# A change to a kernel

A Trainium2 kernel in raw Bass for eight cores. Each change is traced through the code before it is run; then its result is given, and at the end why.

## The inputs

From the reference program:

~~~python
D_MODEL = 1024
BATCH = 4
SEQ = 4096
DEPTH = 1
HEAD_DIM_A = 64
N_HEADS_A = 8
WIDTH_A = N_HEADS_A * HEAD_DIM_A
DILATED_BRANCHES = ((128, 1), (512, 4), (2048, 16))
N_HEADS_B = 8
QK_NOPE_DIM = 64
QK_ROPE_DIM = 32
V_HEAD_DIM = 64
QK_HEAD_DIM_B = QK_NOPE_DIM + QK_ROPE_DIM
Q_LORA_RANK = 768
KV_LORA_RANK = 256
WIDTH_B = N_HEADS_B * V_HEAD_DIM
ROPE_THETA = 10000.0
MIX_WIDTH = WIDTH_A + WIDTH_B
D_FF = 4 * D_MODEL
REL_BUCKETS = 32
REL_MAX_DIST = 2048
Q_BLOCK = 128
EPS = 1e-6
IN_SPLITS = (WIDTH_A, WIDTH_A, WIDTH_A, Q_LORA_RANK, KV_LORA_RANK, QK_ROPE_DIM)
IN_WIDTH = sum(IN_SPLITS)
def setup_inputs(seed: int = 0) -> dict:
    key = jax.random.key(seed)
    ks = jax.random.split(key, 20)
    f32 = jnp.float32
    def nrm(k, shape, fan_in):
        return jax.random.normal(k, shape, f32) * (fan_in ** -0.5)
    def gain(k, n):
        return 1.0 + 0.05 * jax.random.normal(k, (n,), f32)
    x = jax.random.normal(ks[0], (BATCH, SEQ, D_MODEL), f32)
    offset = jax.random.randint(ks[1], (BATCH, 1), 0, 1024, dtype=jnp.int32)
    positions = jnp.arange(SEQ, dtype=jnp.int32)[None, :] + offset
    return {
        "x": x,
        "positions": positions,
        "norm_mix_g": gain(ks[2], D_MODEL),
        "w_in": nrm(ks[3], (D_MODEL, IN_WIDTH), D_MODEL),
        "qnorm_a_g": gain(ks[4], HEAD_DIM_A),
        "knorm_a_g": gain(ks[5], HEAD_DIM_A),
        "rel_bias": 0.5 * jax.random.normal(ks[6], (REL_BUCKETS, N_HEADS_A), f32),
        "cq_norm_g": gain(ks[7], Q_LORA_RANK),
        "ckv_norm_g": gain(ks[8], KV_LORA_RANK),
        "w_uq": nrm(ks[9], (Q_LORA_RANK, N_HEADS_B * QK_HEAD_DIM_B), Q_LORA_RANK),
        "w_ukv": nrm(ks[10], (KV_LORA_RANK, N_HEADS_B * (QK_NOPE_DIM + V_HEAD_DIM)), KV_LORA_RANK),
        "qnorm_b_g": gain(ks[11], QK_HEAD_DIM_B),
        "knorm_b_g": gain(ks[12], QK_HEAD_DIM_B),
        "w_o": nrm(ks[13], (MIX_WIDTH, D_MODEL), MIX_WIDTH),
        "norm_ffn_g": gain(ks[14], D_MODEL),
        "w_ff1": nrm(ks[15], (D_MODEL, D_FF), D_MODEL),
        "w_ff2": nrm(ks[16], (D_FF, D_MODEL), D_FF),
    }
~~~

## The kernel

This version passes the check below. Parts that the changes do not touch are left out, as marked.

~~~python
import math
import contextlib
import numpy as np
import concourse.bass as bass
import concourse.mybir as mybir
from concourse.bass_utils import run_bass_kernel_spmd
F32 = mybir.dt.float32
BF16 = mybir.dt.bfloat16
I32 = mybir.dt.int32
AF = mybir.ActivationFunctionType
ALU = mybir.AluOpType
AXX = mybir.AxisListType.X
S = 4096
D = 1024
NOWN = 2048
EPS = 1e-6
LU = 2304
# ... lines 18 to 24 left out
class Arena:
# ... lines 26 to 34 left out
    def b16(self, n, parts=128):
        off = self.alloc(2 * n)
        return self.ap[0:parts, off // 2: off // 2 + n]
    def f32(self, n, parts=128, dt=F32):
        off = self.alloc(4 * n)
        return self.ap[0:parts, off // 2: off // 2 + 2 * n].bitcast(dt)
# ... lines 41 to 44 left out
    def wait_ge(self, sem, value):
        if value > self.known.get(id(sem), 0):
            self.known[id(sem)] = value
            self.e.wait_ge(sem, value)
def r3(ap, b):
    return ap.rearrange("p (a b) -> p a b", b=b)
class Order:
# ... lines 52 to 57 left out
    def add(self, *step):
        self.steps.append(step)
# ... lines 60 to 71 left out
    def later(self, slots, fn):
        self.due.append((self.slot + slots, fn))
# ... lines 74 to 84 left out
            self.turn()
    def cut(self):
# ... lines 87 to 99 stand in the diff
        return [lambda: x(0), lambda: x(1), lambda: (tr(0), x(2)), lambda: (tr(1), x(3)), lambda: tr(2), lambda: tr(3)]
    def normed(tag, s, t):
        b, u = O.ring("P", PB)
# ... lines 103 to 105 left out
        def stats():
            O.add("st", tag, s, t, b, u, n, O.use(6), O.nth("stg"))
        O.later(2, stats)
    def ck(s, j):
        b, u = O.ring("P", PB)
# ... lines 111 to 161 left out
    def slots(s):
        M = s // 2
# ... lines 164 to 176 left out
        out += [lambda j=j: vb(s, j) for j in range(4)]
        if own:
# ... lines 179 to 184 stand in the diff
    for s in range(8):
        main = slots(s)
# ... lines 187 to 197 left out
def units_a(M):
    out = []
    for i in range(max(0, 4 * M - 8), 4 * M + 4):
        for other in (0, 1):
            if other and i < 4 * M - 7:
                continue
            i0, i1 = max(i, 4 * M), min(i + 8 - other, 4 * M + 3) + 1
            out.append((8 * (i // 4) + 4 * other + i % 4, i0 - 4 * M, i1 - 4 * M, 2 * (i0 - i) + other))
    first = [v for v in out if v[0] == 8 * M]
# ... lines 207 to 213 left out
def order_attention(O, kind, tiles, lag):
    groups = []
    for load, M, h, units in tiles:
        f = O.nth("f")
        for k, unit in enumerate(units):
            groups.append((load, M, h, f, unit, k == 0, k == len(units) - 1))
    g0 = O.so_far("g")
    def score(k):
        load, M, h, f, unit, first, last = groups[k]
        g = O.nth("g")
        if first:
            O.add("ld", load + 1)
        O.add("S", kind, g, load, M, h, unit, first)
    def value(k):
        load, M, h, f, unit, first, last = groups[k]
# ... lines 229 to 240 stand in the diff
            if kind == "a":
                O.add("ma", g0 + k, load, unit)
            elif unit[2]:
                O.add("mb", g0 + k, O.nth("mb"), unit)
        if k >= lag:
            value(k - lag)
        O.turn()
    return O.cut()
def order_ffn(O):
    for i in range(16 + 3):
        if i < 16:
            for half in range(2):
                b, u = O.ring("wo", PB)
                O.add("wo", i, half, b, u)
# ... lines 255 to 268 left out
def build_program():
    nc = bass.Bass("TRN2", target_bir_lowering=False)
    def din(name, shape, dt=F32):
        return nc.dram_tensor(name, list(shape), dt, kind="ExternalInput").ap()
    def scratch(name, shape, dt=BF16):
        return nc.dram_tensor(name, list(shape), dt, kind="Internal").ap()
    xr = din("xr", [S, D])
# ... lines 276 to 291 left out
    out_d = nc.dram_tensor("out", [NOWN, D], F32, kind="ExternalOutput").ap()
    uscr = scratch("uscr", [8, 128, LU])
# ... lines 294 to 300 left out
    h1_d = scratch("h1_d", [NOWN, D], F32)
    rd_d = scratch("rd_d", [32, 1024], F32)
    O = Order()
# ... lines 304 to 311 stand in the diff
        arena_t = es.enter_context(nc.sbuf_tensor("arena", [128, ARENA_BYTES // 2], BF16))
        pairT = [es.enter_context(nc.psum_tensor(f"pp{i}", [128, 1024], F32)) for i in range(4)]
        def sem(name):
            return es.enter_context(nc.semaphore(name))
        pairs = [p[:] for p in pairT]
        ps = [pairs[b // 2][:, (b % 2) * 512:(b % 2) * 512 + 512] for b in range(8)]
        full = [sem(f"full{b}") for b in range(8)]
        free = [sem(f"free{b}") for b in range(8)]
        bar = sem("phase_end")
        con_sp, con_gp, con_ms = sem("con_sp"), sem("con_gp"), sem("con_ms")
        w_ck, w_ka, w_cq, w_ukv_in, w_va, w_uq_in, w_qa = (sem(n) for n in (
            "w_ck", "w_ka", "w_cq", "w_ukv_in", "w_va", "w_uq_in", "w_qa"))
# ... lines 324 to 330 stand in the diff
        ck_ss, ck_ln, ck_rs, kr_raw = sem("ck_ss"), sem("ck_ln"), sem("ck_rs"), sem("kr_raw")
        kr_tmp, kr_rot, krs_out = sem("kr_tmp"), sem("kr_rot"), sem("krs_out")
        stat_free = sem("stat_free")
        kb_sq, kst_done, ssk_ln, rk_done = sem("kb_sq"), sem("kst_done"), sem("ssk_ln"), sem("rk_done")
        va_out = [sem(f"va_out{i}") for i in range(2)]
        vb_out = [sem(f"vb_out{i}") for i in range(2)]
        va_one, vb_one = sem("va_one"), sem("vb_one")
        cq_sq, cqs_done, rq_ln, rq_done = sem("cq_sq"), sem("cqs_done"), sem("rq_ln"), sem("rq_done")
        q_sq, q_tmp, q_rope, q_red, q_ln, q_rs, q_n, qb_out = (sem(n) for n in (
# ... lines 340 to 352 stand in the diff
        o_out = [sem(f"o_out{i}") for i in range(2)]
        A = Arena(arena_t, ARENA_BYTES)
        ident, onesblk, tri = A.b16(128), A.b16(128), A.b16(128)
        gcols = A.f32(32)
        ones1 = A.b16(1)
        gkn, seen = A.f32(1), A.f32(32)
        rkB3 = r3(A.f32(256), 8)
        small = A.f32(16)
        base = A.top
        Wck3 = r3(A.b16(8 * 288), 288)
        Wka3, Wva3, Wqa3 = (r3(A.b16(8 * 512), 512) for _ in range(3))
# ... lines 364 to 370 stand in the diff
        lnv = A.f32(512)
        rstd = [A.f32(512) for _ in range(2)]
# ... lines 373 to 375 left out
        junk_c, junk_r = A.b16(256), A.f32(32)
        ckt3 = r3(A.b16(4 * 256), 256)
        ckT3 = r3(A.b16(2 * 512), 512)
        krw3, krt3 = r3(A.f32(128), 32), r3(A.f32(128), 32)
        krm3 = r3(A.f32(128), 32)
        krr3 = r3(A.b16(128), 32)
        krs = A.b16(512)
        sqk = [A.b16(512) for _ in range(2)]
# ... lines 384 to 386 left out
        VbS = [A.b16(8 * 4 * 65).rearrange("p (h n d) -> p h n d", h=8, n=4, d=65) for _ in range(2)]
        cq3, sqc3 = r3(A.b16(6 * 512), 512), r3(A.b16(6 * 512), 512)
# ... lines 389 to 395 left out
        qn3 = [r3(A.b16(768), 96) for _ in range(2)]
        QbS3 = r3(A.b16(8 * 512, parts=96), 512)
        grow = A.f32(64)
        invf_row = A.f32(16)
        end_p = A.top
# ... lines 401 to 408 stand in the diff
        sin_tm, cos_tm = st.f32(512), st.f32(512)
        pti, ptf = st.f32(32, dt=I32), st.f32(32)
        assert st.top <= trig_end
        A.top = base
        mixA3 = r3(A.b16(4 * 2048), 2048)
        mixB3 = r3(A.b16(4 * 2048), 2048)
        mix_end = A.top
        W13 = r3(A.b16(8 * 4096), 4096)
        Wo = A.b16(8 * 1024)
        Wo3 = r3(Wo, 1024)
        w1_end = A.top
        KV = []
# ... lines 421 to 427 stand in the diff
        rcp = [A.f32(8) for _ in range(2)]
        PA = []
        A.top = mix_end
        for i in range(2):
            PA.append(dict(TT=r3(A.b16(2 * NTT), NTT), K=A.b16(S), Q=A.b16(NOWN), V=r3(A.b16(32 * 130), 130)))
        assert A.top <= w1_end
        A.top = w1_end
        W2lo3, W2hi3 = r3(A.b16(24 * 1024), 1024), r3(Wo, 1024)
        hnT4 = A.b16(4 * 8 * 512).rearrange("p (c k t) -> p c k t", c=4, k=8, t=512)
# ... lines 437 to 442 stand in the diff
        def pe_p(q, e):
            for t in plan_p:
                k = t[0]
                if k == "tt":
                    _, h, n, b, u = t
                    w = min(512, LU - n * 512)
# ... lines 449 to 453 left out
                elif k == "tr":
                    _, n, b, u = t
                    q.wait_ge(con_gp, 48)
                    q.wait_ge(xs_done, n + 1)
                    q.wait_ge(free[b], u)
                    pst = ps[b].bitcast(BF16)
                    for kk in range(8):
                        mm = e.transpose(pst[:, kk * 128:(kk + 1) * 128], xs_p[n % 2][:, kk * 128:(kk + 1) * 128], ident)
                    mm.then_inc(full[b], 1)
                elif k == "ck":
# ... lines 464 to 467 left out
                    for kk in range(8):
                        mm = e.matmul(ps[b][:, 0:288], lhsT=xnT3[s % 2][:, kk, j * 128:(j + 1) * 128], rhs=Wck3[:, kk, :],
                                      start=(kk == 0), stop=(kk == 7))
                    mm.then_inc(full[b], 1)
                elif k == "pj":
# ... lines 473 to 477 left out
                    W = Wka3 if tag == "ka" else Wqa3
                    for kk in range(8):
                        mm = e.matmul(ps[b], lhsT=W[:, kk, ft * 128:(ft + 1) * 128], rhs=xnT3[s % 2][:, kk, :],
# ... lines 481 to 488 left out
                elif k == "va":
# ... lines 490 to 492 left out
                    for kk in range(8):
                        mm = e.matmul(ps[b], lhsT=xnT3[s % 2][:, kk, j * 128:(j + 1) * 128], rhs=Wva3[:, kk, :],
                                      start=(kk == 0), stop=(kk == 7))
                    mm.then_inc(full[b], 1)
                elif k == "cq":
# ... lines 498 to 500 left out
                    for kk in range(8):
                        mm = e.matmul(ps[b], lhsT=Wcq3[:, kk, ft * 128:(ft + 1) * 128], rhs=xnT3[0][:, kk, :],
                                      start=(kk == 0), stop=(kk == 7))
                    mm.then_inc(full[b], 1)
                elif k == "ctr":
# ... lines 506 to 510 left out
                    for kk in range(2):
                        for j in range(4):
                            mm = e.transpose(pst[:, kk * 512 + j * 128:kk * 512 + (j + 1) * 128],
                                             ckt3[:, j, kk * 128:(kk + 1) * 128], ident)
                    mm.then_inc(full[b], 1)
                elif k == "krt":
# ... lines 517 to 520 left out
                    for j in range(4):
                        mm = e.transpose(pst[0:32, j * 128:(j + 1) * 128], krr3[:, j, :], ident)
                    mm.then_inc(full[b], 1)
                elif k == "kb":
# ... lines 525 to 528 left out
                    for kk in range(2):
                        mm = e.matmul(ps[b], lhsT=Wuk3[:, kk, ft * 128:(ft + 1) * 128], rhs=ckT3[:, kk, :],
                                      start=(kk == 0), stop=(kk == 1))
                    mm.then_inc(full[b], 1)
                elif k == "kst":
# ... lines 534 to 537 left out
                    for j in range(4):
                        mm = e.matmul(ps[7][:, j * 8 + 2 * ft:j * 8 + 2 * ft + 2], lhsT=sqk[n % 2][:, j * 128:(j + 1) * 128],
                                      rhs=onesblk[:, 0:128:64], start=True, stop=True)
                    mm.then_inc(kst_done, 1)
                elif k == "cqs":
# ... lines 543 to 545 left out
                    for j in range(4):
                        for ft in range(6):
                            mm = e.matmul(ps[7][:, j:j + 1], lhsT=sqc3[:, ft, j * 128:(j + 1) * 128], rhs=ones1,
                                          start=(ft == 0), stop=(ft == 5))
                    mm.then_inc(cqs_done, 1)
                elif k == "vb":
                    _, s, j, b, u = t
                    q.wait_ge(free[b], u)
                    for kk in range(2):
                        mm = e.matmul(ps[b], lhsT=ckT3[:, kk, j * 128:(j + 1) * 128], rhs=Wuv3[:, kk, :],
                                      start=(kk == 0), stop=(kk == 1))
                    mm.then_inc(full[b], 1)
                elif k == "qb":
# ... lines 559 to 562 left out
                    for b, u, c0, c1 in ((b1, u1, 0, 480), (b2, u2, 480, 768)):
                        q.wait_ge(free[b], u)
                        for kk in range(6):
                            mm = e.matmul(ps[b][:, 0:c1 - c0], lhsT=cq3[:, kk, j * 128:(j + 1) * 128],
                                          rhs=Wuq3[:, kk, c0:c1], start=(kk == 0), stop=(kk == 5))
                        mm.then_inc(full[b], 1)
                elif k == "qtr":
# ... lines 570 to 574 left out
                    for h in range(8):
                        mm = e.transpose(pst[0:96, h * 128:(h + 1) * 128], qn3[w % 2][:, h, :], ident)
                    mm.then_inc(full[b], 1)
        def pe_attention(q, e, plan):
            for t in plan:
                k = t[0]
                if k == "S":
# ... lines 582 to 621 stand in the diff
                                          rhs=pf[:, lo * 128:hi * 128], start=first, stop=stop)
                    mm.then_inc(pv_done, 1)
        def pe_c(q, e):
            for t in plan_c:
                k = t[0]
                if k == "wo":
                    _, i, half, b, u = t
                    q.wait_ge(wo_in, 32)
                    q.wait_ge(free[b], u)
                    for f in range(8):
                        mixed = (mixA3 if f < 4 else mixB3)[:, f % 4, i * 128:(i + 1) * 128]
                        mm = e.matmul(ps[b], lhsT=mixed, rhs=Wo3[:, f, half * 512:(half + 1) * 512],
                                      start=(f == 0), stop=(f == 7))
                    mm.then_inc(full[b], 1)
                elif k == "htr":
                    _, i, b, u = t
                    q.wait_ge(hs_done, i + 1)
                    q.wait_ge(free[b], u)
                    pst = ps[b].bitcast(BF16)
                    for kk in range(8):
                        mm = e.transpose(pst[:, kk * 128:(kk + 1) * 128], xs_c[i % 2][:, kk * 128:(kk + 1) * 128], ident)
                    mm.then_inc(full[b], 1)
                elif k == "up":
# ... lines 645 to 649 left out
                    for kk in range(8):
                        mm = e.matmul(ps[b], lhsT=W13[:, kk, f * 128:(f + 1) * 128], rhs=hnT4[:, c, kk, :],
                                      start=(kk == 0), stop=(kk == 7))
                    mm.then_inc(full[b], 1)
                elif k == "dn":
                    _, c, j, half, b, u = t
                    q.wait_ge(free[b], u)
                    for f in range(32):
# ... lines 658 to 660 left out
                        mm = e.matmul(ps[b], lhsT=hid3[:, f, j * 128:(j + 1) * 128],
                                      rhs=(W2lo3[:, f, :] if f < 24 else W2hi3[:, f - 24, :])[:, half * 512:(half + 1) * 512],
                                      start=(f == 0), stop=(f == 31))
                    mm.then_inc(full[b], 1)
        def act_p(q, e):
# ... lines 666 to 670 left out
            for t in plan_p:
                k = t[0]
                if k == "tt" and t[2] % 2 == 1:
                    _, h, n, b, u = t
                    q.wait_ge(full[b], u + 1)
                    if h >= 2:
                        q.wait_ge(ust_out[h % 2], 16 * (h // 2))
# ... lines 678 to 688 stand in the diff
                    q.wait_ge(x_ss, n + 1)
                    e.activation(out=ln, in_=ss, func=AF.Ln, scale=1.0 / 1024.0, bias=EPS).then_inc(x_ln, 1)
                    q.wait_ge(x_ln, n + 1)
                    e.activation(out=rs, in_=ln, func=AF.Exp, scale=-0.5).then_inc(x_rs, 1)
                elif k == "sq":
# ... lines 694 to 697 left out
                    e.activation(out=sq_p[n % 2], in_=ps[b], func=AF.Square).then_inc(sq_done, 1)
                elif k == "st":
# ... lines 700 to 707 left out
                elif k == "ck":
# ... lines 709 to 712 left out
                    e.activation(out=junk_c, in_=ps[b][:, 0:256], func=AF.Square, accum_out=ssc[:, n:n + 1]).then_inc(ck_ss, 1)
                    e.activation(out=junk_r, in_=ps[b][:, 256:288], func=AF.Square, accum_out=ssr[:, n:n + 1]).then_inc(ck_ss, 1)
# ... lines 715 to 740 left out
                elif k == "cq":
# ... lines 742 to 745 left out
                    e.activation(out=sqc3[:, ft, :], in_=ps[b], func=AF.Square).then_inc(cq_sq, 1)
# ... lines 747 to 769 left out
        def act_attention(q, e, plan):
            for t in plan:
# ... lines 772 to 787 stand in the diff
                if t[0] == "hx":
                    i = t[1]
                    ss, ln, rs = (small[:, 4 * (i % 2) + v:4 * (i % 2) + v + 1] for v in range(3))
                    q.wait_ge(free[wo_bank[i, 1][0]], wo_bank[i, 1][1] + 1)
# ... lines 792 to 798 stand in the diff
                    e.activation(out=rs, in_=ln, func=AF.Exp, scale=-0.5).then_inc(h_rs, 1)
                elif t[0] == "up":
# ... lines 801 to 807 left out
        def dve_trig(q, e):
            at = [0]
            def done(i):
# ... lines 811 to 832 left out
        def dve_p(q, e):
# ... lines 834 to 853 left out
            for t in plan_p:
# ... lines 855 to 898 left out
                elif k == "ctr":
# ... lines 900 to 904 left out
                    for kk in range(2):
                        half = e.tensor_scalar(out=ckT3[:, kk, :], in0=pst[:, kk * 512:(kk + 1) * 512],
# ... lines 907 to 937 left out
                elif k == "qn":
# ... lines 939 to 943 left out
                    e.tensor_tensor(out=qn3[w % 2], in0=qf3[w % 3], in1=rqh.unsqueeze(2).to_broadcast([128, 8, 96]),
                                    op=ALU.mult).then_inc(q_n, 1)
# ... lines 946 to 950 left out
        def dve_attention(q, e, plan):
            for t in plan:
                k = t[0]
                if k == "ma":
                    _, g, load, unit = t
                    n, i0, i1, dist = unit
                    ni = i1 - i0
                    q.wait_ge(e_done, g + 1)
# ... lines 959 to 976 stand in the diff
            for t in plan_c:
                k = t[0]
# ... lines 979 to 986 stand in the diff
                    c, j = i // 4, i % 4
                    q.wait_ge(full[b], u + 1)
                    g3 = gcols[:, G_FFN:G_FFN + 8].unsqueeze(2).to_broadcast([128, 8, 128])
                    e.tensor_tensor(out=hnT4[:, c, :, j * 128:(j + 1) * 128], in0=r3(ps[b].bitcast(BF16), 128), in1=g3,
                                    op=ALU.mult).then_inc(free[b], 1)
                elif k == "up":
# ... lines 993 to 1000 left out
                    e.tensor_tensor(out=hid3[:, f, :], in0=rl[n % 2], in1=rl[n % 2], op=ALU.mult).then_inc(hid_done, 1)
                elif k == "dn":
                    _, c, j, half, b, u = t
# ... lines 1004 to 1006 left out
                    hs = h1t[n % 2][:, half * 512:(half + 1) * 512]
                    e.tensor_tensor(out=hs, in0=ps[b], in1=hs, op=ALU.add).then_inc(free[b], 1)
        def gp_p(q, e):
# ... lines 1010 to 1012 left out
            def w_cols(W3, c0, c1, done):
                e.dma_start(out=W3, in_=w_in[:, c0:c1].rearrange("(k p) c -> p k c", p=128)).then_inc(done, 16)
# ... lines 1015 to 1024 left out
            q.wait_ge(con_sp, 80)
            for t in plan_p:
                k = t[0]
# ... lines 1028 to 1034 stand in the diff
                    n0 = 4 * s
                    q.wait_ge(tab_done, 23)
                    q.wait_ge(kr_raw, n0 + 4)
# ... lines 1038 to 1040 left out
                    e.tensor_tensor(out=krm3, in0=krw3, in1=CAk3[:, n0:n0 + 4, :], op=ALU.mult).then_inc(kr_tmp, 1)
                    e.tensor_tensor(out=krt3[:, :, 0:16], in0=krw3[:, :, 16:32], in1=SBk3[:, n0:n0 + 4, 0:16],
                                    op=ALU.mult).then_inc(kr_tmp, 1)
                    e.tensor_tensor(out=krt3[:, :, 16:32], in0=krw3[:, :, 0:16], in1=SBk3[:, n0:n0 + 4, 16:32],
                                    op=ALU.mult).then_inc(kr_tmp, 1)
# ... lines 1046 to 1059 left out
                elif k == "qb":
# ... lines 1061 to 1066 left out
                    e.tensor_tensor(out=qsq3[w % 2], in0=qf, in1=qf, op=ALU.mult).then_inc(q_sq, 1)
# ... lines 1068 to 1071 left out
                    e.tensor_tensor(out=qm3, in0=qf[:, :, 64:96], in1=ca, op=ALU.mult).then_inc(q_tmp, 1)
                    e.tensor_tensor(out=qt3[:, :, 0:16], in0=qf[:, :, 80:96], in1=sa, op=ALU.mult).then_inc(q_tmp, 1)
                    e.tensor_tensor(out=qt3[:, :, 16:32], in0=qf[:, :, 64:80], in1=sb, op=ALU.mult).then_inc(q_tmp, 1)
                    q.wait_ge(q_tmp, 3 * w + 3)
                    q.wait_ge(q_sq, w + 1)
                    e.tensor_tensor(out=qf[:, :, 64:96], in0=qm3, in1=qt3, op=ALU.add).then_inc(q_rope, 1)
            q.wait_ge(con_gp, 48)
# ... lines 1079 to 1087 stand in the diff
                if kind == "a":
                    dst = mixA3[half * 64:half * 64 + 64, h, M * 512:(M + 1) * 512]
                else:
                    dst = mixB3[(h % 2) * 64:(h % 2) * 64 + 64, h // 2, M * 1024 + half * 512:M * 1024 + (half + 1) * 512]
                q.wait_ge(fm_done, 2 * f + half)
                e.tensor_tensor(out=dst, in0=osb[f % 3][0:64, hc], in1=rbc[f % 2][:, hc], op=ALU.mult).then_inc(fm_done, 1)
# ... lines 1094 to 1100 stand in the diff
                            in_=w_o[:, g * 512:(g + 1) * 512].rearrange("(k p) c -> p k c", p=128)).then_inc(wo_in, 16)
# ... lines 1102 to 1135 stand in the diff
            for dst, src in ((pti, postm_d), (invf_row, invf_d), (gcols, gcols_d), (grow, grow_d)):
                e.dma_start(out=dst, in_=src).then_inc(con_sp, 16)
# ... lines 1138 to 1147 stand in the diff
                        q.wait_ge(free[bb], uu + 1)
                    e.dma_start(out=uscr[h], in_=ust[h % 2]).then_inc(ust_out[h % 2], 16)
                elif k == "st":
# ... lines 1151 to 1188 left out
        def load_tile(q, e, load):
            d = ld_in[load % 2]
            if load < 4:
                P = PA[load % 2]
                e.dma_start(out=P["Q"], in_=qa_d[load]).then_inc(d, 16)
                e.dma_start(out=P["K"], in_=ka_d[load]).then_inc(d, 16)
                for hd in range(2):
                    h = 2 * load + hd
                    e.dma_start(out=P["TT"][:, hd, :],
                                in_=bass.AP(uscr.tensor, h * 128 * LU + 127, [[LU - 1, 128], [1, NTT]])).then_inc(d, 16)
                e.dma_start(out=P["V"], in_=va_d[load]).then_inc(d, 16)
            else:
                M, h = (load - 4) // 8, (load - 4) % 8
                P = KV[load % 2]
                nb = 16 * (M + 1)
                r0 = (h % 2) * 64
                e.dma_start(out=P["Q"], in_=qb_d[h][:, M * 1024:(M + 1) * 1024]).then_inc(d, 16)
                e.dma_start(out=P["K"][0:64, 0:nb * 128], in_=kb_d[h // 2][r0:r0 + 64, 0:nb * 128]).then_inc(d, 16)
                e.dma_start(out=P["K"][64:96, 0:nb * 128], in_=kr_d[:, 0:nb * 128]).then_inc(d, 16)
                e.dma_start(out=P["V"][:, 0:nb, :], in_=vb_d[h][:, 0:nb, :]).then_inc(d, 16)
        def sp_attention(q, e, plan, loads):
            for t in plan:
                k = t[0]
                if k == "ld" and t[1] in loads:
                    load = t[1]
                    if load in (2, 3) or load >= 6:
                        q.wait_ge(pv_done, load_end[load - 2] + 1)
                    if load not in loaded:
                        loaded.add(load)
                        load_tile(q, e, load)
                elif k == "oc":
# ... lines 1220 to 1226 stand in the diff
                    e.dma_start(out=rd_d[f].rearrange("(p c) -> p c", c=8), in_=rcp[f % 2]).then_inc(rd_out, 16)
                    q.wait_ge(rd_out, 16 * (f + 1))
                    q.wait_ge(fm_done, 2 * (f - 1))
                    e.dma_start(out=rbc[f % 2], in_=bass.AP(rd_d.tensor, f * 1024, [[0, 64], [1, 1024]])).then_inc(rb_bc[f % 2], 16)
        loaded = set()
        def sp_a(q, e):
            loaded.add(0)
            load_tile(q, e, 0)
            sp_attention(q, e, plan_a, (1, 2, 3, 4))
        def sp_b(q, e):
            sp_attention(q, e, plan_b, tuple(range(5, 20)))
        def sp_c(q, e):
            for t in plan_c:
# ... lines 1240 to 1261 stand in the diff
                elif k == "os":
                    _, c, j = t
                    n = 4 * c + j
                    for half in range(2):
                        q.wait_ge(free[dn_bank[c, j, half][0]], dn_bank[c, j, half][1] + 1)
                    e.dma_start(out=out_d[n * 128:(n + 1) * 128, :], in_=h1t[n % 2]).then_inc(o_out[n % 2], 16)
# ... lines 1268 to 1270 left out
        every = plan_p + plan_a + plan_b + plan_c
        xT_bank = {t[1]: t[2:4] for t in every if t[0] == "tr"}
        cq_bank = {t[1:3]: t[3:5] for t in every if t[0] == "cq"}
        st_use = {t[6]: t[7] for t in every if t[0] == "st"}
# ... lines 1275 to 1336 left out
    mult = ((oc <= 128).astype(np.float32) + ((oc % 4 == 0) & (oc <= 512)).astype(np.float32)
            + ((oc % 16 == 0) & (oc <= 2048)).astype(np.float32))
    oh = np.zeros((32, LU), np.float32)
    oh[t5_bucket(oc), x] = mult * valid
    tri = (np.arange(128)[None, :] >= np.arange(128)[:, None]).astype(np.float32)
# ... lines 1342 to 1344 left out
    for M in range(4):
# ... lines 1346 to 1366 left out
    oh, tri = static_consts()
# ... lines 1368 to 1381 left out
        m.update(xr=np.concatenate([zx if k < 0 else xb[k] for k in order]),
                 pos_tm=np.ascontiguousarray(np.stack([zp if k < 0 else pb[k] for k in order], axis=1)),
                 seen=np.ascontiguousarray(np.tile(np.array([k >= 0 for k in order], f32)[None, :], (128, 1))))
# ... lines 1385 to 1401 left out
~~~

## The check

Each version is built for the chip and then run in the instruction-level simulator with its race detector on. The run must end, and the outputs must be finite and agree with the reference within bounds. A version can fail by a data race, a semaphore race, a deadlock, NaN or inf, wrong values, a read of memory that it has not written, or a refusal by the build. The simulator fills memory that was never written with NaN and refuses most reads of bytes that still belong to an earlier tile. The race detector takes semaphore waits and drains, with what follows from them, as order. Queue order serves between TensorE's matmuls and transposes, except in the row-tile case below; on another engine it does not order a compute instruction's write after an earlier compute instruction's read, whatever the distance. It also counts as data races, when nothing orders them, two engines on one PSUM bank and 32-partition quadrant, reads included; two matmuls from different row tiles of one tiling mode into one bank and quadrant; and two Pool instructions in which different Q7 cores both read or both write the same 16 partitions, the cores being counted from each operand's start partition. A wait on an engine's compute instruction covers its earlier compute instructions. Most reads of SBUF or PSUM bytes last written under another tensor's name are refused, padding included.

## Change 1, to the kernel above

~~~diff
--- before.py
+++ after.py
@@ -87,13 +87,18 @@
         self.settle()
         done, self.steps = self.steps, []
         return done
+SP3 = (0, 1, 3)
 PB = (0, 1, 2, 3)
 TB = (4, 5)
 def order_proj(O):
+    def norm_and_next(n):
+        O.add("xn", n)
+        if n + 5 < 32:
+            O.add("xl", n + 5)
     def rows(s):
         def x(j):
             O.add("x", 4 * s + j)
-            O.later(2, lambda: O.add("xn", 4 * s + j))
+            O.later(2, lambda: norm_and_next(4 * s + j))
         def tr(j):
             b, u = O.ring("T", TB)
             O.add("tr", 4 * s + j, b, u)
@@ -179,6 +184,8 @@
             for j in range(4):
                 out += [lambda j=j: qb(M, j), lambda j=j: normed("qa", s, j)]
         return out
+    for n in range(5):
+        O.add("xl", n)
     for fn in rows(0):
         fn()
         O.turn()
@@ -229,12 +236,13 @@
         O.add("PV", kind, g0 + k, load, M, h, f, unit, first, last, O.so_far("mb"))
         if last:
             O.add("oc", kind, f, g0 + k)
-            O.later(4, lambda: O.add("rc", f))
-            O.later(8, lambda: O.add("fm", kind, f, M, h))
+            O.later(10, lambda: O.add("rc", f))
+            O.later(18, lambda: O.add("fm", kind, f, M, h))
     score(0)
+    score(1)
     for k in range(len(groups) + lag):
-        if k + 1 < len(groups):
-            score(k + 1)
+        if k + 2 < len(groups):
+            score(k + 2)
         if k < len(groups):
             load, M, h, f, unit, first, last = groups[k]
             O.add("E", kind, g0 + k, h, unit)
@@ -304,8 +312,8 @@
     plan_p = order_proj(O)
     tiles_a = [(4 * 0 + p, M, p, units_a(M)) for p in range(4) for M in range(4)]
     tiles_b = [(4 + 8 * M + h, M, h, units_b(M)) for M in range(2) for h in range(8)]
-    plan_a = order_attention(O, "a", tiles_a, 2)
-    plan_b = order_attention(O, "b", tiles_b, 2)
+    plan_a = order_attention(O, "a", tiles_a, 3)
+    plan_b = order_attention(O, "b", tiles_b, 3)
     plan_c = order_ffn(O)
     NSTG = 6
     with contextlib.ExitStack() as es:
@@ -324,7 +332,7 @@
         rb_in, oh_in, rb_exp, eb_done = sem("rb_in"), sem("oh_in"), sem("rb_exp"), sem("eb_done")
         ust_out, tt_dve, tt_act = [sem(f"ust_out{i}") for i in range(2)], sem("tt_dve"), sem("tt_act")
         prep, trig_done, tab_done = sem("prep"), sem("trig_done"), sem("tab_done")
-        x_in = [sem(f"x_in{i}") for i in range(3)]
+        x_in = [sem(f"x_in{i}") for i in range(5)]
         x_ss, x_ln, x_rs, xs_done = sem("x_ss"), sem("x_ln"), sem("x_rs"), sem("xs_done")
         sq_done, rs_done = sem("sq_done"), sem("rs_done")
         stg_out = [sem(f"stg_out{i}") for i in range(NSTG)]
@@ -340,13 +348,13 @@
             "q_sq", "q_tmp", "q_rope", "q_red", "q_ln", "q_rs", "q_n", "qb_out"))
         ld_in = [sem(f"ld_in{i}") for i in range(2)]
         s_full, e_done, ma_done, mb_done, pv_done = sem("s_full"), sem("e_done"), sem("ma_done"), sem("mb_done"), sem("pv_done")
-        oc_done, den_in, rc_done, rd_out, fm_done = sem("oc_done"), sem("den_in"), sem("rc_done"), sem("rd_out"), sem("fm_done")
+        oc_done, den_in, rc_done, rd_out, fm_done = sem("oc_done"), [sem(f"den_in{i}") for i in range(2)], sem("rc_done"), sem("rd_out"), sem("fm_done")
         rb_bc = [sem(f"rb_bc{i}") for i in range(2)]
         w1_in = [sem(f"w1_in{g}") for g in range(8)]
         w2_in = [sem(f"w2_in{g}") for g in range(8)]
         wo_in = sem("wo_in")
-        hx_in = [sem(f"hx_in{i}") for i in range(2)]
-        hs_out = [sem(f"hs_out{i}") for i in range(2)]
+        hx_in = [sem(f"hx_in{i}") for i in range(6)]
+        hs_out = [sem(f"hs_out{i}") for i in range(6)]
         h_ss, h_ln, h_rs, hs_done = sem("h_ss"), sem("h_ln"), sem("h_rs"), sem("hs_done")
         hid_done = sem("hid_done")
         ho_in = [sem(f"ho_in{i}") for i in range(2)]
@@ -364,7 +372,7 @@
         Wcq3 = r3(A.b16(8 * 768), 768)
         Wuk3, Wuv3 = r3(A.b16(2 * 512), 512), r3(A.b16(2 * 512), 512)
         Wuq3 = r3(A.b16(6 * 768), 768)
-        xbuf = [A.f32(1024) for _ in range(3)]
+        xbuf = [A.f32(1024) for _ in range(5)]
         xs_p = [A.b16(1024) for _ in range(2)]
         xnT3 = [r3(A.b16(8 * 512), 512) for _ in range(2)]
         sq_p = [A.b16(512) for _ in range(2)]
@@ -401,8 +409,8 @@
         st = Arena(arena_t, ARENA_BYTES)
         st.top = end_p
         relb, eb = st.f32(8, parts=32), st.b16(8 * 128, parts=32)
+        ust = [st.b16(LU) for _ in range(2)]
         oh = st.b16(LU, parts=32)
-        ust = [st.b16(LU) for _ in range(2)]
         st.top = trig_at
         ang, nf, rr, tt_ = st.f32(512), st.f32(512), st.f32(512), st.f32(512)
         posi = tt_.bitcast(I32)
@@ -421,7 +429,7 @@
         for i in range(2):
             KV.append(dict(K=A.b16(S, parts=96), Q=A.b16(1024, parts=96),
                            V=r3(A.b16(32 * 65), 65)))
-        pb3 = [r3(A.b16(1024), 512) for _ in range(4)]
+        pb3 = [r3(A.b16(1024), 512) for _ in range(6)]
         osb = [A.f32(1024, parts=65) for _ in range(3)]
         rbc = [A.f32(1024, parts=64) for _ in range(2)]
         den = [A.f32(8) for _ in range(2)]
@@ -437,6 +445,8 @@
         xs_c = [A.b16(1024) for _ in range(2)]
         h1t = [A.f32(1024) for _ in range(2)]
         rl = [t.bitcast(F32) for t in xs_c]
+        late = W2lo3[:, 16:24, :].rearrange("p a b -> p (a b)").bitcast(F32)
+        wt = h1t + [late[:, i * 1024:(i + 1) * 1024] for i in range(4)]
         A.top = base
         hid3 = r3(A.b16(32 * 512), 512)
         assert A.top <= mix_end
@@ -582,40 +592,40 @@
                     _, kind, g, load, M, h, unit, first = t
                     if first:
                         q.wait_ge(ld_in[load % 2], ld_need[load])
-                    q.wait_ge(e_done, g - 1)
+                    q.wait_ge(e_done, g - 2)
                     if kind == "a":
                         n, i0, i1, _ = unit
                         P = PA[load % 2]
                         for hd in range(2):
                             rows = slice(hd * 64, hd * 64 + 64)
-                            mm = e.matmul(pairs[g % 2][:, hd * 512 + i0 * 128:hd * 512 + i1 * 128],
+                            mm = e.matmul(pairs[SP3[g % 3]][:, hd * 512 + i0 * 128:hd * 512 + i1 * 128],
                                           lhsT=P["K"][rows, n * 128:(n + 1) * 128],
                                           rhs=P["Q"][rows, M * 512 + i0 * 128:M * 512 + i1 * 128], start=True, stop=True)
                     else:
                         n, i0, _ = unit
                         P = KV[load % 2]
                         for lo, hi in halves(i0):
-                            mm = e.matmul(pairs[g % 2][:, lo * 128:hi * 128], lhsT=P["K"][:, n * 128:(n + 1) * 128],
+                            mm = e.matmul(pairs[SP3[g % 3]][:, lo * 128:hi * 128], lhsT=P["K"][:, n * 128:(n + 1) * 128],
                                           rhs=P["Q"][:, lo * 128:hi * 128], start=True, stop=True)
                     mm.then_inc(s_full, 1)
                 elif k == "PV":
                     _, kind, g, load, M, h, f, unit, first, last, masks = t
                     if first:
-                        q.wait_ge(oc_done, f - 1)
-                    ot = pairs[2 + f % 2]
+                        q.wait_ge(oc_done, f)
+                    ot = pairs[2]
                     if kind == "a":
                         q.wait_ge(ma_done, g + 1)
                         n, i0, i1, _ = unit
                         for hd in range(2):
                             mm = e.matmul(ot[0:65, hd * 512 + i0 * 128:hd * 512 + i1 * 128],
                                           lhsT=PA[load % 2]["V"][:, n, hd * 65:(hd + 1) * 65],
-                                          rhs=pb3[g % 4][:, hd, i0 * 128:i1 * 128], start=first, stop=last)
+                                          rhs=pb3[g % 6][:, hd, i0 * 128:i1 * 128], start=first, stop=last)
                     else:
                         q.wait_ge(e_done, g + 1)
                         n, i0, _ = unit
                         if unit[2]:
                             q.wait_ge(mb_done, mask_of[g] + 1)
-                        pf = pb3[g % 4].rearrange("p a b -> p (a b)")
+                        pf = pb3[g % 6].rearrange("p a b -> p (a b)")
                         for lo, hi in halves(i0):
                             stop = last or (lo < 4 and n == lo_last[M])
                             mm = e.matmul(ot[0:65, lo * 128:hi * 128], lhsT=KV[load % 2]["V"][:, n, :],
@@ -678,11 +688,11 @@
                     e.activation(out=ust[h % 2][:, n * 512:(n + 1) * 512], in_=ps[b], func=AF.Copy).then_inc(free[b], 1)
                 elif k == "x":
                     n = t[1]
-                    q.wait_ge(x_in[n % 3], 16 * (n // 3 + 1))
+                    q.wait_ge(x_in[n % 5], 16 * (n // 5 + 1))
                     if n >= 2:
                         q.wait_ge(full[xT_bank[n - 2][0]], xT_bank[n - 2][1] + 1)
                     q.wait_ge(xs_done, n - 1)
-                    e.activation(out=xs_p[n % 2], in_=xbuf[n % 3], func=AF.Square, accum_out=small[:, 4 * (n % 2):4 * (n % 2) + 1]).then_inc(x_ss, 1)
+                    e.activation(out=xs_p[n % 2], in_=xbuf[n % 5], func=AF.Square, accum_out=small[:, 4 * (n % 2):4 * (n % 2) + 1]).then_inc(x_ss, 1)
                 elif k == "xn":
                     n = t[1]
                     ss, ln, rs = (small[:, 4 * (n % 2) + i:4 * (n % 2) + i + 1] for i in range(3))
@@ -772,16 +782,16 @@
                 if t[0] == "E":
                     _, kind, g, h, unit = t
                     q.wait_ge(s_full, g + 1)
-                    q.wait_ge(pv_done, g - 3)
+                    q.wait_ge(pv_done, g - 5)
                     if kind == "a":
                         n, i0, i1, _ = unit
                         cols = slice(i0 * 128, i1 * 128)
-                        e.activation(out=pb3[g % 4][:, :, cols], in_=r3(pairs[g % 2], 512)[:, :, cols],
+                        e.activation(out=pb3[g % 6][:, :, cols], in_=r3(pairs[SP3[g % 3]], 512)[:, :, cols],
                                      func=AF.Exp, scale=SCALE_A).then_inc(e_done, 1)
                     else:
                         n, i0, _ = unit
-                        pf = pb3[g % 4].rearrange("p a b -> p (a b)")
-                        e.activation(out=pf[:, i0 * 128:1024], in_=pairs[g % 2][:, i0 * 128:1024],
+                        pf = pb3[g % 6].rearrange("p a b -> p (a b)")
+                        e.activation(out=pf[:, i0 * 128:1024], in_=pairs[SP3[g % 3]][:, i0 * 128:1024],
                                      func=AF.Exp, scale=rkB3[:, n, h:h + 1]).then_inc(e_done, 1)
         def act_c(q, e):
             for t in plan_c:
@@ -792,7 +802,7 @@
                     if i >= 2:
                         q.wait_ge(full[htr_bank[i - 2][0]], htr_bank[i - 2][1] + 1)
                         q.wait_ge(hs_done, i - 1)
-                    e.activation(out=xs_c[i % 2], in_=h1t[i % 2], func=AF.Square, accum_out=ss).then_inc(h_ss, 1)
+                    e.activation(out=xs_c[i % 2], in_=wt[i % 6], func=AF.Square, accum_out=ss).then_inc(h_ss, 1)
                     q.wait_ge(h_ss, i + 1)
                     e.activation(out=ln, in_=ss, func=AF.Ln, scale=1.0 / 1024.0, bias=EPS).then_inc(h_ln, 1)
                     q.wait_ge(h_ln, i + 1)
@@ -959,18 +969,25 @@
                     q.wait_ge(ld_in[load % 2], ld_need[load])
                     t0 = PA[load % 2]["TT"][:, 0, dist * 128:dist * 128 + 128]
                     ttv = bass.AP(t0.tensor, t0.offset, [list(t0.ap[0]), [NTT, 2], [256, ni], [1, 128]])
-                    p0 = pb3[g % 4][:, 0, i0 * 128:i0 * 128 + 128]
+                    p0 = pb3[g % 6][:, 0, i0 * 128:i0 * 128 + 128]
                     pv4 = bass.AP(p0.tensor, p0.offset, [list(p0.ap[0]), [512, 2], [128, ni], [1, 128]])
                     e.tensor_tensor(out=pv4, in0=pv4, in1=ttv, op=ALU.mult).then_inc(ma_done, 1)
+                elif k == "mb":
+                    _, g, m, unit = t
+                    i0 = unit[1]
+                    pv = pb3[g % 6].rearrange("p a b -> p (a b)")[:, i0 * 128:(i0 + 1) * 128]
+                    q.wait_ge(e_done, g + 1)
+                    e.tensor_tensor(out=pv, in0=pv, in1=tri, op=ALU.mult).then_inc(mb_done, 1)
                 elif k == "oc":
                     _, kind, f, g = t
                     q.wait_ge(pv_done, g + 1)
                     q.wait_ge(fm_done, 2 * (f - 2))
-                    q.wait_ge(den_in, 16 * (f - 2))
-                    e.tensor_copy(out=osb[f % 3], in_=pairs[2 + f % 2][0:65, :]).then_inc(oc_done, 1)
+                    if f >= 3:
+                        q.wait_ge(den_in[(f - 3) % 2], 16 * ((f - 3) // 2 + 1))
+                    e.tensor_copy(out=osb[f % 3], in_=pairs[2][0:65, :]).then_inc(oc_done, 1)
                 elif k == "rc":
                     f = t[1]
-                    q.wait_ge(den_in, 16 * (f + 1))
+                    q.wait_ge(den_in[f % 2], 16 * (f // 2 + 1))
                     q.wait_ge(rd_out, 16 * (f - 1))
                     e.reciprocal(out=rcp[f % 2], in_=den[f % 2]).then_inc(rc_done, 1)
         def dve_c(q, e):
@@ -979,8 +996,8 @@
                 if k == "wo":
                     _, i, half, b, u = t
                     q.wait_ge(full[b], u + 1)
-                    q.wait_ge(hx_in[i % 2], 16 * (i // 2 + 1))
-                    hs = h1t[i % 2][:, half * 512:(half + 1) * 512]
+                    q.wait_ge(hx_in[i % 6], 16 * (i // 6 + 1))
+                    hs = wt[i % 6][:, half * 512:(half + 1) * 512]
                     e.tensor_tensor(out=hs, in0=ps[b], in1=hs, op=ALU.add).then_inc(free[b], 1)
                 elif k == "htr":
                     _, i, b, u = t
@@ -1028,7 +1045,7 @@
                 if k == "xn":
                     n = t[1]
                     q.wait_ge(x_rs, n + 1)
-                    e.tensor_scalar(out=xs_p[n % 2], in0=xbuf[n % 3], scalar1=small[:, 4 * (n % 2) + 2:4 * (n % 2) + 3],
+                    e.tensor_scalar(out=xs_p[n % 2], in0=xbuf[n % 5], scalar1=small[:, 4 * (n % 2) + 2:4 * (n % 2) + 3],
                                     scalar2=1.0, op0=ALU.mult, op1=ALU.mult).then_inc(xs_done, 1)
                 elif k == "krope":
                     s = t[1]
@@ -1079,9 +1096,8 @@
             q.wait_ge(oh_in, 16)
             for done, v in ((w_ck, 16), (w_ka, 16), (w_cq, 16), (w_ukv_in, 64), (w_va, 16), (w_uq_in, 16), (w_qa, 16)):
                 q.wait_ge(done, v)
-        def gp_finish(q, e, t, masks):
+        def gp_finish(q, e, t):
             _, kind, f, M, h = t
-            q.wait_ge(mb_done, masks)
             q.wait_ge(rb_bc[f % 2], 16 * (f // 2 + 1))
             for half in range(2):
                 hc = slice(half * 512, (half + 1) * 512)
@@ -1094,7 +1110,7 @@
         def gp_a(q, e):
             for t in plan_a:
                 if t[0] == "fm":
-                    gp_finish(q, e, t, 0)
+                    gp_finish(q, e, t)
         def gp_b(q, e):
             for g in range(2):
                 e.dma_start(out=Wo3[:, :, g * 512:(g + 1) * 512],
@@ -1102,34 +1118,26 @@
             for g in range(8):
                 e.dma_start(out=W13[:, :, g * 512:(g + 1) * 512],
                             in_=w_ff1[:, g * 512:(g + 1) * 512].rearrange("(k p) c -> p k c", p=128)).then_inc(w1_in[g], 16)
-            done, masks = 32, 0
             for t in plan_b:
-                if t[0] == "mb":
-                    _, g, m, unit = t
-                    masks = m + 1
-                    q.wait_ge(fm_done, done)
-                    i0 = unit[1]
-                    pv = pb3[g % 4].rearrange("p a b -> p (a b)")[:, i0 * 128:(i0 + 1) * 128]
-                    q.wait_ge(e_done, g + 1)
-                    e.tensor_tensor(out=pv, in0=pv, in1=tri, op=ALU.mult).then_inc(mb_done, 1)
-                elif t[0] == "fm":
-                    gp_finish(q, e, t, masks)
-                    done += 2
+                if t[0] == "fm":
+                    gp_finish(q, e, t)
         def gp_c(q, e):
             def w2(g):
                 dst = W2lo3[:, g * 4:(g + 1) * 4, :] if g < 6 else W2hi3[:, g * 4 - 24:g * 4 - 20, :]
                 e.dma_start(out=dst, in_=w_ff2[g * 512:(g + 1) * 512, :].rearrange("(f p) c -> p f c", p=128)).then_inc(w2_in[g], 16)
-            for g in range(6):
+            for g in range(4):
                 w2(g)
             for t in plan_c:
                 if t[0] == "hx":
                     i = t[1]
                     q.wait_ge(h_rs, i + 1)
-                    e.tensor_scalar(out=xs_c[i % 2], in0=h1t[i % 2], scalar1=small[:, 4 * (i % 2) + 2:4 * (i % 2) + 3],
+                    e.tensor_scalar(out=xs_c[i % 2], in0=wt[i % 6], scalar1=small[:, 4 * (i % 2) + 2:4 * (i % 2) + 3],
                                     scalar2=1.0, op0=ALU.mult, op1=ALU.mult).then_inc(hs_done, 1)
             for half in range(2):
                 q.wait_ge(full[wo_bank[15, half][0]], wo_bank[15, half][1] + 1)
-            for g in (6, 7):
+            for i in range(6):
+                q.wait_ge(hs_out[i], 16 * len(range(i, 16, 6)))
+            for g in range(4, 8):
                 w2(g)
         def sp_p(q, e):
             e.dma_start(out=relb, in_=relb_d).then_inc(rb_in, 16)
@@ -1138,10 +1146,10 @@
             e.dma_start(out=seen, in_=seen_d).then_inc(con_sp, 16)
             for t in plan_p:
                 k = t[0]
-                if k == "x":
+                if k == "xl":
                     n = t[1]
-                    q.wait_ge(xs_done, n - 2)
-                    e.dma_start(out=xbuf[n % 3], in_=xr[n * 128:(n + 1) * 128, :]).then_inc(x_in[n % 3], 16)
+                    q.wait_ge(xs_done, n - 4)
+                    e.dma_start(out=xbuf[n % 5], in_=xr[n * 128:(n + 1) * 128, :]).then_inc(x_in[n % 5], 16)
                 elif k == "tt" and t[2] == 4:
                     _, h, n, b, u = t
                     for bb, uu in tt_use[h]:
@@ -1220,7 +1228,7 @@
                     _, kind, f, g = t
                     q.wait_ge(oc_done, f + 1)
                     q.wait_ge(rc_done, f - 1)
-                    e.dma_start(out=den[f % 2], in_=osb[f % 3][64:65, :]).then_inc(den_in, 16)
+                    e.dma_start(out=den[f % 2], in_=osb[f % 3][64:65, :]).then_inc(den_in[f % 2], 16)
                 elif k == "rc":
                     f = t[1]
                     q.wait_ge(rc_done, f + 1)
@@ -1240,22 +1248,23 @@
                 k = t[0]
                 if k == "hx":
                     i = t[1]
-                    for v in (0, 1) if i == 0 else (i + 1,):
+                    for v in range(5) if i == 0 else (i + 4,):
                         if v < 16:
-                            if v >= 2:
-                                q.wait_ge(hs_out[v % 2], 16 * (v // 2))
-                                q.wait_ge(hs_done, v - 1)
+                            if v >= 6:
+                                q.wait_ge(hs_out[v % 6], 16 * (v // 6))
+                                q.wait_ge(hs_done, v - 5)
                             row = (v // 4) * 1024 + (v % 4) * 128
-                            e.dma_start(out=h1t[v % 2], in_=xr[row:row + 128, :]).then_inc(hx_in[v % 2], 16)
+                            e.dma_start(out=wt[v % 6], in_=xr[row:row + 128, :]).then_inc(hx_in[v % 6], 16)
                     q.wait_ge(free[wo_bank[i, 0][0]], wo_bank[i, 0][1] + 1)
                     q.wait_ge(free[wo_bank[i, 1][0]], wo_bank[i, 1][1] + 1)
-                    e.dma_start(out=h1_d[i * 128:(i + 1) * 128, :], in_=h1t[i % 2]).then_inc(hs_out[i % 2], 16)
+                    e.dma_start(out=h1_d[i * 128:(i + 1) * 128, :], in_=wt[i % 6]).then_inc(hs_out[i % 6], 16)
                 elif k == "dn" and t[3] == 0:
                     _, c, j, half, b, u = t
                     n = 4 * c + j
                     for v in (0, 1) if n == 0 else (n + 1,):
                         if v < 16:
-                            q.wait_ge(hs_out[v % 2], 128)
+                            for i in range(6):
+                                q.wait_ge(hs_out[i], 16 * len(range(i, 16, 6)))
                             q.wait_ge(hs_done, 16)
                             q.wait_ge(o_out[v % 2], 16 * (v // 2))
                             e.dma_start(out=h1t[v % 2], in_=h1_d[v * 128:(v + 1) * 128, :]).then_inc(ho_in[v % 2], 16)
~~~

### Trace

1. The diff, in its order.
 - `order_proj`: steps `xl` 0..4 at the start, then `xl n+5` after `xn n`; `SP3` added.
 - `order_attention`: `rc` at +10 slots, `fm` at +18, scores two ahead, lag 3.
 - Semaphores: five `x_in`, two `den_in`, six `hx_in`, six `hs_out`.
 - Buffers: `xbuf` 3→5, `ust` and `oh` swapped, `pb3` 4→6, and `late`/`wt` views over `W2lo3[:, 16:24, :]`.
 - PE: S in pairs 0, 1, 3; PV in pair 2 only. ACT: `E` and `x`/`hx` indices.
 - DVE: takes `mb` from Pool; `oc`, `rc` and `wo` waits.
 - Pool: `gp_finish` without masks; `gp_c` loads W2 groups 0..3 first and 4..7 at the end.
 - SP: `xl`, `den_in`, the `hx` prefetch into `wt`, and the waits before `ho_in` loads.

2. Input ring. `xl n` waits `xs_done` at n-4, so row n-5 has been scaled on Pool. That scaling waited on `x_rs`, which follows ACT's Square of the same row.
 - n=5 waits 1 and writes xbuf[0]; n=17 waits 13 and writes xbuf[2]; n=31 waits 27 and writes xbuf[1].
 - `x_in[n % 5]` reaches 16·(n//5+1): 16 for n=4, 32 for n=5, 112 for n=31.
 - Could SP wait on work later in the plan? `xl n+5` stands directly after `xn n`, the step that gives `xs_done` n+1, so the wait points back. At most one load per semaphore is open.

3. Score pairs. S for g writes SP3[g%3] after `q.wait_ge(e_done, g - 2)`, which means E of g-3 is done, the previous reader of that pair.
 - g=3 waits 1 and reuses pair 0; g=5 waits 3 and reuses pair 3.
 - Pair 2 (banks 4, 5) is not in `SP3`, so S and PV share no bank.
 - E for g writes pb3[g%6] after `pv_done` g-5, so PV of g-6 has read it. The counts use g across both phases.

4. Single output pair. The first PV of f waits `oc_done` f, so copy f-1 has left pair 2. Can this cycle?
 - Iteration k orders S(k+2), E(k), mask(k), PV(k-3), then `oc`.
 - Before `oc`, DVE has only the mask of k, which needs E(k) and S(k); both were issued earlier.
 - E(k) needs PV(k-6). S(k+2) needs E(k-1). Every wait points back, so no cycle appears.

5. Later finish. In kind a, `units_a` gives 8, 16, 23, 23 units for M=0..3.
 - After an M=3 tile, the next `oc` can come 8 slots later, before the old `rc` at +10. That makes two `den` loads open at once, on separate semaphores by f%2.
 - `den[f % 2]` is rewritten after `rc_done` f-1, so the reciprocal of f-2 is done. That `rc` is in the plan before `oc` f, because two intervals are at least 24 slots.
 - `oc` f waits fm of f-3, at +18, while three intervals are at least 47 slots. `osb[f % 3]` is also freed by `den_in[(f-3)%2]` at 16·((f-3)//2+1): f=3 waits den_in[0] at 16, f=4 den_in[1] at 16.
 - `rbc` at f waits `fm_done` 2(f-1), so fm of f-2; that step is at +18 against `rc` f at 24+10 or later. No cycle.

6. Loads in kind b. `ld load+1` stands at the first score of a load, at iteration G-2, and SP waits for PV G-1, at iteration G+2. The printed lines give 16 key blocks for M=0 (`nb`); `units_b` itself is left out. With about 16 units, `rc` of the tile before the one that PV G-1 ends is near G-4, already ahead of `ld`, so SP holds nothing that PV needs.

7. Mask on DVE. `tri`, `pv` and the output are SBUF at partition 0, so the operands are legal. PV waits `mask_of[g] + 1`, and E for g+6 waits that PV, so no reader or writer crosses it. Pool's old `mb_done` waits ordered only Pool's own work.

8. Space. After `w1_end`, attention holds 28800 (KV) + 12288 (`pb3`) + 12288 + 8192 + 128 = 61696 B. The FFN phase holds 49152 + 32768 + 4096 + 8192 = 94208 B from the same mark, so `pb3` fits. `xbuf` adds 8192 B to the projection phase; several of its allocations are left out, so that sum cannot be formed. Swapping `ust` and `oh` leaves the top alone.

9. `wt` layout. f rows 16..23 are 8·1024 bf16 = 4096 fp32, or four tiles: late[0] is f16-17, late[1] f18-19, late[2] f20-21, late[3] f22-23. So wt[2], wt[3] lie in W2 group 4, and wt[4], wt[5] in group 5.
 - SP writes wt[v%6] for v≥6 after `hs_out[v % 6]` at 16·(v//6) and `hs_done` v-5, so Pool has read v-6. v=6 waits 16 and 1; v=15 waits 32 and 10.
 - At the end `hs_out` must be 48, 48, 48, 48, 32, 32; `len(range(i,16,6))` gives 3,3,3,3,2,2.

10. Who still reads `late` when groups 4 and 5 are loaded? Pool's lines are printed whole:
 `e.tensor_scalar(out=xs_c[i % 2], in0=wt[i % 6], ...).then_inc(hs_done, 1)`, then `q.wait_ge(full[wo_bank[15, half][0]], ...)`, then the six `hs_out` waits, then `w2(4)`.
 - i=15 reads wt[3] = late[1]; i=14 reads wt[2] = late[0]. `w2(4)` is a DMA that writes f16..19, exactly those bytes.
 - The ACT Square of row 15 is covered, because Pool waited `h_rs` 16.
 - The DMA stores out of `wt` are covered by `hs_out`.
 - Is Pool's own read of row 15 covered? `full[wo_bank[15, ...]]` comes from PE's projection of row 15. It precedes DVE's add, hence precedes the norm, hence says nothing of the scaling.
 - `hs_out[3]` at 48 comes from SP's store of row 15, which waits only `free[wo_bank[15, ...]]`, DVE's add. SP's last `hs_done` wait before that store is 10. The other `hs_out` values belong to earlier rows.
 - Nothing after the last `tensor_scalar` waits `hs_done` 16, and there is no drain.

11. Does Pool's queue order close it? The Trainium skill's GPSIMD page says that completion gates what waits on the instruction's semaphore and does not hold back the next Pool instruction; the cores finish their shares separately. The check also does not take queue order outside TensorE as ordering a write after an earlier compute instruction's read. The store and scaling of row 15 both follow DVE's add in parallel, so the waits cannot imply the scaling on any schedule.

12. Was this pair present before? Groups 4 and 5 then went to memory that no `hx` step read, and the late groups 6, 7 went into `Wo`, read by PE alone; the `full` waits covered that. The pair is new with `wt`.

13. Remaining places. SP's `h1t` reload waits every `hs_out` and `hs_done` 16, so that reuse is closed. PE's use of W2 waits in left-out lines.

14. Forecast: steps 2 to 8 close. The fault is the unordered pair of Pool's scaling reads of rows 14 and 15 in `wt[2]`/`wt[3]` and the `w2(4)` DMA write. For row 15 it holds on every schedule, so the race detector should report it near the end of the projection part of the FFN phase.

Verdict before the run: it fails with a data race (chance of passing: 8 in 100).

### Result

The version failed with a data race.

~~~text
RaceCondition: Single-core race (core 0)
WRITE(arena) without proper synchronization with prior op READ(arena) which is Pool instruction #271, but this WRITE is only synchronized with Pool instructions through #270. The current op is SDMA packets on SWDGE queue 0 (qPoolDynamic) engines 0,1,2,3,4,5,6,7,8,9,10,11,12,13,14,15 (#28 on engine 0).
Prior Instruction I-15747 :  PL TensorScalarPtr out=[dt.bfloat16@arena_set+99424:[[106400, 128], [1, 1024]]] in=[dt.float32@arena_set+37424:[[53200, 128], [1, 1024]], dt.float32@arena_set+546:[[53200, 128], [1, 1]], 1] op0=AluOpType.mult reverse0=False op1=AluOpType.mult reverse1=False apply_transpose=False is_tensor_scalar_addr=False is_scalar_tensor_tensor=False is_tensor_tensor_scan=False negate_second_output=False  update:S[hs_done]++1
Current Instruction I-15758 :  PL DMACopy out=[dt.bfloat16@arena_set+74848:[[106400, 128], [1024, 4], [1, 1024]]] in=[dt.float32@w_ff2_set+2097152:[[1024, 128], [131072, 4], [1, 1024]]] queue=qPoolDynamic mode=Copy oob_is_err=True cce_op=AluOpType.bypass single_packet=False ant_dge_precooked=False  update:S[w2_in4]+=16
~~~

## Trying a fix

Step 10 found this. `I-15747` scales row 14: fp32 offset 37424 and bf16 offset 74848 both start at byte 149696, `wt[2]`. `I-15758`, `w2_in4`, is `w2(4)`. Pool must wait `hs_done` 16 before groups 4 and 5; that covers row 15 too.

~~~diff
--- before.py
+++ after.py
@@ -1138,4 +1138,5 @@
             for i in range(6):
                 q.wait_ge(hs_out[i], 16 * len(range(i, 16, 6)))
+            q.wait_ge(hs_done, 16)
             for g in range(4, 8):
                 w2(g)
~~~

Sixteen `hx` steps raise `hs_done` to 16, all ahead of the new wait on Pool, so it completes without help from later work. The DMAs of groups 4 to 7 then follow every scaling read. SP's `h1t` reload already waits 16. No bytes are added. What remains is a second fault hidden later in the FFN phase, where PE's W2 waits stand in left-out lines; that risk is small. Chance of passing: 90 in 100.

The patched version passed the check.

The run confirms that `q.wait_ge(hs_done, 16)` removes the reported pair and that no second fault shows in the check; the patched version was not run on a chip. The patch cures the fault. It gives up the overlap of the last scalings with groups 4 to 7, of which only group 4 needs the wait: group 5 fills `wt[4]` and `wt[5]`, last read for rows 10 and 11, and groups 6 and 7 go to `Wo`.

## Why change 1 failed

The deciding rule is the check's: on an engine other than TensorE, queue order does not put a write after an earlier compute instruction's read, so the DMA that Pool issues must come after a wait or an explicit drain from which the end of the scaling follows. `h_rs` at 16 reaches only to row 13, since the Square of row 15 waits `hs_done` at 14; `hs_done` at 16 covers rows 14 and 15. Before the change, groups 4 and 5 were loaded into rows that no `hx` step read.

Whether a chip is exposed too is open (not run): the Trainium skill's GPSIMD page says Pool completion gates what waits on the semaphore and does not hold back the next Pool instruction.

The trace in hindsight. The forecast was right. Step 10 decided it, with step 11 for the queue rule; the pair in the message is the one that the trace named for row 14, while row 15 in `wt[3]` is not named.

Step 4 says "DVE has only the mask of `k`", but `dve_attention` also carries `rc` steps from earlier turns; step 5 places them.

Step 6 rested on the left-out `units_b`, and step 8 left the projection sum open. The pass of the patched version, which differs by one wait, settles the doubts about space, the single output pair and the `den_in` waits for the check alone.

To carry over. When a weight region is lent out as working tiles, list each engine that reads a tile last, and look for a wait from which the end of that read follows, directly or through another engine's waits, before the DMA that fills the region, also where the same Pool queue issued both.
